# A change to a kernel

A Trainium2 kernel in raw Bass. Each change is traced through the code before it is run; then its result is given, and at the end why.

## The inputs

From the reference program:

~~~python
D_MODEL = 1024
BATCH = 1
SEQ = 512
DEPTH = 2
NSA_HEADS = 8
NSA_KV_HEADS = 2
NSA_GROUP = NSA_HEADS // NSA_KV_HEADS
HEAD_DIM = 64
ROPE_DIMS = HEAD_DIM // 4
ROPE_THETA = 500000.0
CMP_BLOCK = 32
CMP_STRIDE = 16
CMP_HIDDEN = 2 * HEAD_DIM
SLC_BLOCK = 64
SLC_TOPK = 16
WINDOW = 512
Q_BLOCK = 128
SLC_Q_CHUNK = 32
NSA_WIDTH = NSA_HEADS * HEAD_DIM
KV_WIDTH = NSA_KV_HEADS * HEAD_DIM
S5_WIDTH = 256
S5_GROUP_CH = 16
S5_GROUPS = S5_WIDTH // S5_GROUP_CH
S5_STATE = 64
N_BRANCHES = 2
N_EXPERT_GROUPS = 4
EXPERTS_PER_GROUP = 8
N_EXPERTS = N_EXPERT_GROUPS * EXPERTS_PER_GROUP
EXPERT_TOP_K = 2
EXPERT_FF = 512
MOE_BLOCK = 128
RMS_EPS = 1e-6
NEG_BIG = -1e30
IN_COLS = NSA_WIDTH + 6 * KV_WIDTH + 3 * NSA_HEADS + S5_WIDTH + N_BRANCHES * D_MODEL
kernel_name = 'hybrid_nsa_s5_hiermoe_trunk'
~~~

The reference program's inputs, by name, type and shape:

~~~text
x: float32 [1, 512, 1024]
positions: int32 [1, 512]
norm_mix: float32 [2, 1024]
norm_ffn: float32 [2, 1024]
w_in: float32 [2, 1024, 3608]
q_gain: float32 [2, 64]
k_gain: float32 [2, 64]
cmp_k_pos: float32 [2, 32, 64]
cmp_k_w1: float32 [2, 2048, 128]
cmp_k_w2: float32 [2, 128, 64]
cmp_v_pos: float32 [2, 32, 64]
cmp_v_w1: float32 [2, 2048, 128]
cmp_v_w2: float32 [2, 128, 64]
s5_a_re: float32 [2, 16, 64]
s5_a_im: float32 [2, 16, 64]
s5_log_dt: float32 [2, 16]
s5_b_re: float32 [2, 16, 64, 16]
s5_b_im: float32 [2, 16, 64, 16]
s5_c_re: float32 [2, 16, 16, 64]
s5_c_im: float32 [2, 16, 16, 64]
s5_d: float32 [2, 256]
s5_glu: float32 [2, 256, 512]
proj_nsa: float32 [2, 512, 1024]
proj_s5: float32 [2, 256, 1024]
w_out: float32 [2, 1024, 1024]
router_group: float32 [2, 1024, 4]
router_group_bias: float32 [2, 4]
router_expert: float32 [2, 1024, 32]
router_expert_bias: float32 [2, 32]
expert_gate: float32 [2, 32, 1024, 512]
expert_up: float32 [2, 32, 1024, 512]
expert_down: float32 [2, 32, 512, 1024]
~~~

## The kernel

This version passes the check below. Parts that the changes do not touch are left out, as marked.

~~~python
from contextlib import ExitStack
import itertools
import numpy as np
import concourse.bass as bass
from concourse import mybir
F32 = mybir.dt.float32
I32 = mybir.dt.int32
BF16 = mybir.dt.bfloat16
ALU = mybir.AluOpType
ACT = mybir.ActivationFunctionType
AX = mybir.AxisListType
P = 128
D = 1024
S = 512
NT = S // P
KD = D // P
DEPTH = 2
HEADS = 8
KVH = 2
GRP = HEADS // KVH
DH = 64
HALF = 8
NCMP = 31
CSTR = 16
CBLK = 32
NST = 8
SCH = 16
S5L = 4
S5J = S // S5L
CH = 2 * SCH
NE = 32
# ... lines 32 to 37 stand in the diff
BIG = 1e30
SCALE = DH ** -0.5
C_Q, C_KC, C_KS, C_G, C_U, C_GA, C_GS = 0, 512, 768, 1280, 1304, 1560, 2584
CW = 256
TWO_PI = 2 * np.pi
PI_1 = 6.28125
PI_2 = float(np.float32(np.float64(int((TWO_PI - PI_1) * 2 ** 21)) / 2 ** 21))
PI_3 = float(np.float32(TWO_PI - PI_1 - PI_2))
PI_MAX = 3.1415925
ROUND = 12582912.0
GATES = [0, 1, 2, 3, 8, 9, 10, 11, 12, 13, 14, 15, 4, 5, 6, 7]
CHUNKS = ([("w_in", C_Q, KD, CW), ("w_in", C_Q + CW, KD, CW), ("w_in", C_KS, KD, CW), ("w_in", C_U, KD, CW),
           ("w_in", C_KC, KD, CW)]
          + [("w_in", C_GA + CW * (g // 2), KD, CW) for g in GATES[::2]]
          + [("proj_s5", 0, 2, D), ("proj_nsa", 0, 4, 512), ("proj_nsa", 512, 4, 512)])
# ... lines 53 to 59 left out
GROUPS += [("hid", 0), ("hid", 1), ("cmp", 0), ("cmp", 1), ("tkc", 0)]
# ... lines 61 to 64 left out
FILL = [("gate", i) for i in GATES[:7]] + [("z", m) for m in range(4)] + [("gate", i) for i in GATES[7:]]
FIDX = {g: i for i, g in enumerate(FILL)}
FLEN = [KD if g[0] == "gate" else 2 for g in FILL]
# ... lines 68 to 87 left out
def trunk(nc, a, out):
    with ExitStack() as ctx:
        def sb(name, shape, dt=F32):
            return ctx.enter_context(nc.sbuf_tensor(name, shape, dt))
        sems = {"mix": [], "exp": []}
        def sem(name, part="mix"):
            s = ctx.enter_context(nc.semaphore(name))
            if part:
                sems[part].append(s)
            return s
        x = sb("x", [P, NT, D])
        h = sb("h", [P, NT, D])
        hT = sb("hT", [P, KD, S])
        raw = h
        mergedT = hT
        spare_slot = sb("spare_slot", [P, KD * FF])
# ... lines 104 to 106 left out
        def view(at_kb, *shape):
            n = int(np.prod(shape))
            v = arena[:, int(at_kb * KB):int(at_kb * KB) + n]
            names = "abcd"[:len(shape)]
            if len(shape) == 1:
                return v
            return v.rearrange(f"p ({' '.join(names)}) -> p {' '.join(names)}", **dict(zip(names, shape)))
        slots = [spare_slot] + [view(k, KD * FF) for k in (114, 0, 16, 32, 48, 64, 80)]
        slots += [hT.rearrange("p k s -> p (k s)"), h.rearrange("p t d -> p (t d)")]
        NSLOT = len(slots)
        BODY = 8
        LOADS = 6 * BODY
        KINDS = ("gate", "up", "down")
        def uses(s):
            return len(range(s, LOADS, NSLOT))
        def last_load(s):
            return s + NSLOT * (uses(s) - 1)
# ... lines 124 to 134 stand in the diff
        share_b = spare_slot[:, NT * P:2 * NT * P].rearrange("p (t c) -> p t c", t=NT)
        shareT = spare_slot[:, 2 * NT * P:3 * NT * P].rearrange("p (t c) -> p t c", t=NT)
        ring = [view(8 * i, KD * CW) for i in range(NRING)]
        gates = view(32, 16, S)
        qT = view(64, GRP, S)
        kT = view(72, 2, S)
        w_last = view(64, KD, CW + 24)
        k2 = view(76, 2, KVH + 1, S // 2)
        w1 = view(82, 2, 16, P)
        prob = view(76, 2, GRP, S)
        pT = view(92, 4, S)
        oT = view(100, GRP, S)
        lb = view(100, 2, NST, S5L, CH)
# ... lines 148 to 157 left out
        sT = view(110, 2, S)
        rot_c, rot_s = (view(114 + 4 * i, NST, S5J) for i in range(2))
        zval, zsig = (view(114 + 4 * i, 2, S) for i in range(2))
        gT = view(122, 2, S)
        sq = view(122, D)
        spare = spare_slot
        w_glu = spare[:, D:2 * D].rearrange("p (k n) -> p k n", k=2)
        bbt = spare[:, 2 * D:2 * D + 512].rearrange("p (i t c) -> p i t c", i=4, t=NST)
        sbm = spare[:, 2 * D + 512:2 * D + 768].rearrange("p (i t c) -> p i t c", i=2, t=NST)
        toep = spare[:, 0:D].rearrange("p (t i c) -> p t i c", t=NST, i=S5L)
        cT = spare[:, 2 * D + 768:2 * D + 1280].rearrange("p (i k n) -> p i k n", i=2, k=2)
        dmat = spare[:, 2 * D + 1280:2 * D + 1536].rearrange("p (t c) -> p t c", t=NST)
        rtmp = spare[:, 2 * D:2 * D + 384].rearrange("p (i g d) -> p i g d", i=4, g=12)
# ... lines 171 to 178 stand in the diff
        causal = h[:, 0, 0:P]
        before = h[:, 2, 0:P]
        before_h = sb("before_h", [P, P], BF16)
        ones_h = sb("ones_h", [P, P], BF16)
        member = sb("member", [P, NT, NE], BF16)
        iota_i = h[:, 3, 0:P].bitcast(I32)
        iota_f = sb("iota_f", [P, P])
        row_f = sb("row_f", [P, NT, 2])
        cmpmask = h[:, 1, 0:NT * (NCMP + 1)].rearrange("p (t c) -> p t c", t=NT)
        ident_h = sb("ident_h", [P, P], BF16)
        causal_h = sb("causal_h", [P, P], BF16)
        half_i = view(125, 2).bitcast(I32)
        cmpmask_h = sb("cmpmask_h", [P, NT, NCMP + 1], BF16)
        some = sb("some", [P, 1])
        row_i = view(129.5, NT, 2).bitcast(I32)
        desc = sb("desc", [P, NE])
# ... lines 195 to 201 left out
        g_mix = sb("g_mix", [P, KD])
        g_ffn = sb("g_ffn", [P, KD])
# ... lines 204 to 206 left out
        w_r = sb("w_r", [P, KD, NR])
        b_r = sb("b_r", [P, NR])
# ... lines 209 to 216 left out
        stat = sb("stat", [P, 3, 4])
        qstat = sb("qstat", [P, 3, 66])
        hb = sb("hb", [P, 2])
        kcT = sb("kcT", [P, NCMP + 1])
        nbias = sb("nbias", [P, 2, GRP])
        rsum = sb("rsum", [P, 2, GRP])
        rscale = sb("rscale", [P, 2, GRP])
        rs = sb("rs", [P, 12, NT])
        place = sb("place", [P, 9, NT, 2])
        w_far = sb("w_far", [P, NT, 2])
        w_near = sb("w_near", [P, NT, 2])
        table = sb("table", [P, 2, P], I32)
        slot_tok = sb("slot_tok", [P, 1], I32)
# ... lines 230 to 237 stand in the diff
        bank = ctx.enter_context(nc.psum_tensor("bank", [P, 8, 512], F32))
        x_in = sem("x_in", None)
        pool_const = sem("pool_const", None)
        dve_const = sem("dve_const", None)
        rope_angle = sem("rope_angle", None)
        rope_done = sem("rope_done", None)
        left_mix = sem("left_mix", None)
        left_exp = sem("left_exp", None)
        mix_clear = sem("mix_clear", None)
        exp_clear = sem("exp_clear", None)
        pe_left = sem("pe_left", None)
        x_tile = [sem(f"x_tile{t}", None) for t in range(NT)]
        exp_chain = sem("exp_chain", "exp")
# ... lines 251 to 258 left out
        norm = {}
        for n in ("sums", "mean", "root", "h", "tr", "hT"):
            norm["mix", n] = sem(f"mix_{n}")
        for n in ("sums", "mean", "root", "rstd", "h"):
            norm["ffn", n] = sem(f"ffn_{n}")
# ... lines 264 to 301 left out
        x_mixed = sem("x_mixed")
# ... lines 303 to 309 left out
        slots_ready = sem("slots_ready")
        table_mm = sem("table_mm")
        table_ready = sem("table_ready", "exp")
        shares_ready = sem("shares_ready", "exp")
        shares_turned = sem("shares_turned", "exp")
        shares_copied = sem("shares_copied", "exp")
        y_blank = sem("y_blank", "exp")
        y_near = sem("y_near", "exp")
        r_exp_in = sem("r_exp_in")
        r_exp = sem("r_exp")
        prefix_mm = sem("prefix_mm")
        rounds_ready = sem("rounds_ready", "exp")
        slot_in = [sem(f"slot_in{i}", "exp") for i in range(NSLOT)]
# ... lines 323 to 329 stand in the diff
        rows_in = sem("rows_in", "exp")
        xt_done = sem("xt_done", "exp")
        xg_ready = sem("xg_ready", "exp")
        silu_done = sem("silu_done", "exp")
        act_ready = sem("act_ready", "exp")
        at_done = sem("at_done", "exp")
        at_ready = sem("at_ready", "exp")
        y_ready = sem("y_ready", "exp")
        y_out = sem("y_out", "exp")
        half_done = sem("half_done", "exp")
        comb_step = sem("comb_step", "exp")
        y_tok = [sem(f"y_tok{i}", "exp") for i in range(NT)]
        act_chain = sem("act_chain")
# ... lines 343 to 348 left out
        def last_use(c):
# ... lines 350 to 355 left out
            return merge_mm, KD // 2 if c == 14 else KD
# ... lines 357 to 365 left out
            def do(self, ins):
                self(ins)
                self.sync()
        def wait_reg(eng, s, value):
            eng.wait_ge(s, value)
            eng.sem_inc(tick, 1)
# ... lines 372 to 375 left out
        def lay(name, l):
            ap = a[name]
            if len(ap.shape) == 2:
                return ap[bass.ds(l, 1), :].rearrange("o n -> (o n)")
            if len(ap.shape) == 3:
                return ap[bass.ds(l, 1), :, :].rearrange("o m n -> (o m) n")
            return ap[bass.ds(l, 1), :, :, :].rearrange("o g m n -> (o g) m n")
        block = ctx.enter_context(nc.Block())
        @block.gpsimd
        def _(pool):
# ... lines 386 to 390 left out
            step(pool.memset(ident[:, :], 0.0))
# ... lines 392 to 398 left out
            step(pool.affine_select(out=ident[:, :], in_=ident[:, :], compare_op=ALU.not_equal, fill=1.0,
# ... lines 400 to 411 left out
            step(pool.tensor_copy(ident_h[:, :], ident[:, :]))
            step(pool.tensor_copy(causal_h[:, :], causal[:, :]))
            step(pool.tensor_copy(cmpmask_h[:, :, :], cmpmask[:, :, :]))
            step(pool.tensor_copy(before_h[:, :], before[:, :]))
            step(pool.tensor_copy(iota_f[:, :], iota_i))
            step(pool.tensor_copy(row_f[:, :, :], row_i))
            assert n[0] == N_POOL
            pool.sem_inc(mix_clear, 1)
            pool.sem_inc(exp_clear, 1)
            with pool.Fori(0, DEPTH) as l:
                for i in range(2):
                    pool.memset(k2[:, i, KVH, :], 0.0).then_inc(cpos_zero, 1)
                pool.wait_ge(cpos_zero, 2)
                pool.wait_ge(mix_in, N_MIX_IN)
# ... lines 426 to 440 stand in the diff
                    pool.sem_clear(s)
                pool.sem_inc(mix_clear, 1)
                pool.wait_ge(y_blank, 32)
# ... lines 444 to 450 stand in the diff
                    wait_reg(pool, y_ready, it * 2 + 4)
                    pool.tensor_copy(slot_row[:, :], table[:, 0, bass.ds(it, 1)]).then_inc(row_copied, 1)
                    wait_reg(pool, row_copied, it + 1)
                    scatter(slot_row[:, :])
                    wait_reg(pool, y_out, it * 16 + 16)
                    pool.sem_inc(yslot_free, 1)
                wait_reg(pool, y_ready, earlier * 2 + 2 * (PAIRS - 2) + 4)
                pool.tensor_copy(slot_row[:, :], table[:, 0, bass.ds(earlier + (PAIRS - 2), 1)]).then_inc(row_copied, 1)
                wait_reg(pool, row_copied, earlier + (PAIRS - 1))
                scatter(slot_row[:, :])
                wait_reg(pool, y_out, earlier * 16 + 16 * (PAIRS - 1))
                pool.sem_inc(yslot_free, 1)
                wait_reg(pool, rows_in, earlier * 16 + 16 * PAIRS)
                pool.dma_reset()
                wait_reg(pool, left_exp, l * 4 + 4)
                for s in sems["exp"]:
# ... lines 467 to 469 left out
        def _(sp):
            for t in range(NT):
                sp.dma_start(x[:, t, :], a["x"][0][P * t:P * t + P, :]).then_inc(x_tile[t], 16)
            with sp.Fori(0, DEPTH) as l:
# ... lines 474 to 500 left out
                for g in range(2):
                    small(s5_in, sa[DH * g:DH * g + DH, 2, :], dts[g:g + 1, :].broadcast_to([DH, NST]))
# ... lines 503 to 518 left out
                small(route_in, w_r[:, :, 4:NR], lay("router_expert", l).rearrange("(k p) n -> p k n", p=P))
                small(route_in, b_r[:, 0:4], lay("router_group_bias", l).partition_broadcast(P))
                small(route_in, b_r[:, 4:NR], lay("router_expert_bias", l).partition_broadcast(P))
# ... lines 522 to 529 left out
                def load(i, pair):
                    kind = KINDS[i % 6 // 2]
                    src = a["expert_" + kind][bass.ds(l * NE + 2 * pair + i % 2, 1), :, :]
# ... lines 533 to 544 left out
                sp.wait_ge(merged, KD)
# ... lines 546 to 582 left out
        def _(pe):
# ... lines 584 to 586 left out
            def turn(t):
                pe.wait_ge(norm["mix", "h"], t + 1)
                for q in range(2):
                    i = 2 * t + q
                    if i >= 4:
                        pe.wait_ge(norm["mix", "hT"], i - 3)
                    for k in range(4):
                        m = pe.transpose(bank[:, 4 + i % 4, P * k:P * k + P],
                                         h[:, t, P * (4 * q + k):P * (4 * q + k) + P], ident[:, :])
                    m.then_inc(norm["mix", "tr"], 1)
# ... lines 597 to 601 left out
            def fill(n):
                for _ in range(n):
# ... lines 604 to 606 left out
                    kind, m = FILL[i]
                    if k == 0 and i:
                        pe.wait_ge(fill_evac, i)
                    if kind == "gate":
# ... lines 611 to 620 left out
            def group(g):
# ... lines 622 to 625 left out
                kind = g[0]
                if kind == "tok" and g[1] == 2:
                    pe.wait_ge(norm["mix", "hT"], 2 * g[2] + 2)
                if kind == "u":
                    w = chunk(3)
                    r = mm(b, [(w[:, k, P * g[1]:P * g[1] + P], hT[:, k, :]) for k in range(KD)])
                elif kind in ("kc", "vc"):
                    w = chunk(4)
                    o = P * (kind == "vc")
                    r = mm(b, [(w[:, k, o:o + P], hT[:, k, :]) for k in range(KD)])
                elif kind == "tok" and g[1] == 5:
                    pe.wait_ge(last_in, 16)
                    r = mm(b[:, 0:CW + 24], [(hT[:, k, P * g[2]:P * g[2] + P], w_last[:, k, :]) for k in range(KD)])
                elif kind == "tok":
                    w = chunk(g[1] - 2)
                    r = mm(b[:, 0:CW], [(hT[:, k, P * g[2]:P * g[2] + P], w[:, k, :]) for k in range(KD)])
                elif kind == "hid":
# ... lines 643 to 658 left out
                elif kind == "cmp":
                    pe.wait_ge(pj_evac, GIDX[("hid", g[1])] + 1)
# ... lines 661 to 663 left out
                elif kind == "tq":
                    t = g[1]
                    pe.wait_ge(qk_ready, t + 1)
                    for k in range(GRP):
                        r = pe.transpose(b[:, P * k:P * k + P], qn[:, t, P * k:P * k + P], ident[:, :])
                elif kind == "tk":
                    t = g[1]
                    for k in range(2):
                        o = 512 + 256 * k
                        r = pe.transpose(b[:, P * k:P * k + P], raw[:, t, o:o + P], ident[:, :])
                elif kind == "tkc":
                    pe.wait_ge(kcn_ready, 1)
                    r = pe.transpose(b[:, 0:NCMP], kcn[0:NCMP, :], ident[0:NCMP, 0:NCMP])
                r.then_inc(pj_done, 1)
            def s5_step(g):
                kind = g[0]
                if kind == "s5c":
                    pe.wait_ge(c_placed, 2)
                    for i in range(2):
                        for k in range(2):
                            c = P * (2 * i + k)
                            r = pe.transpose(bank[:, S5B, c:c + P], scm[:, i, k, :], ident[:, :])
                    r.then_inc(s5_tr, 1)
                elif kind == "s5l":
                    pe.wait_ge(lb_ready, 1)
                    pe.wait_ge(s5_mat, 2)
                    for i in range(2):
                        for k in range(2):
                            for j in range(4):
                                r = pe.transpose(bank[:, S5B + 2 * i + k, P * j:P * j + P],
                                                 lb[:, i, 4 * k + j, :, :].rearrange("p a b -> p (a b)"), ident[:, :])
                            r.then_inc(s5_tr, 1)
                elif kind == "s5k":
# ... lines 697 to 703 left out
                elif kind == "s5v":
# ... lines 705 to 745 left out
            def values(n):
# ... lines 747 to 751 left out
                def turn_tile(kt):
# ... lines 753 to 755 left out
                    for i in range(4):
                        if kt == 0:
                            pe.wait_ge(p_ready, 4 * n + i + 1)
                        r = pe.transpose(bank[0:w, 4 + kt % 2, P * i:P * i + P],
                                         prob[:, n % 2, i, P * kt:P * kt + w], ident[:, :])
# ... lines 761 to 779 left out
            def merge():
                ws = chunk(13)
                for m in range(KD):
# ... lines 783 to 789 left out
            def out_part(t, c, k0, k1):
                i = 2 * t + c
                if k0 == 0:
                    pe.wait_ge(w_o_in[c], 16)
                    if i >= 2:
                        pe.wait_ge(x_mixed, i - 1)
                for k in range(k0, k1):
                    r = pe.matmul(bank[:, c, :], mergedT[:, k, P * t:P * t + P], w_o[:, k, 512 * c:512 * c + 512],
                                  start=(k == 0), stop=(k == KD - 1))
                if k1 == KD:
                    r.then_inc(out_mm, 1)
            def turn_x(t, c):
                pe.wait_ge(x_mixed, 2 * t + c + 1)
                if t:
                    pe.wait_ge(xt_copied, 2 * (t - 1) + c + 1)
                for k in range(4):
                    r = pe.transpose(bank[:, 4 + c, P * k:P * k + P], x[:, t, 512 * c + P * k:512 * c + P * k + P], ident[:, :])
                r.then_inc(xt_turned, 1)
            def logits(t, c):
# ... lines 809 to 813 left out
                for k in range(4 * c, 4 * c + 4):
                    r = pe.matmul(bank[:, 6 + t % 2, 0:NR], xT[:, t % 2, k, :], w_r[:, k, :], start=(k == 0), stop=(k == KD - 1))
                if c:
                    r.then_inc(logit_mm, 1)
            def prefix(t):
                pe.wait_ge(member_ready, t + 1)
                dst = bank[:, 6 + t % 2, 64:64 + NE]
# ... lines 821 to 823 left out
                if t == NT - 1:
                    for i in range(NT):
                        r = pe.matmul(bank[:, 6 + t % 2, 96:96 + NE], ones_h[:, :], member[:, i, :],
# ... lines 827 to 834 left out
            def project_out_and_route():
                pe.wait_ge(merged, KD)
                for t in range(NT):
# ... lines 838 to 845 left out
                    out_part(t, 0, 6, KD)
# ... lines 847 to 849 left out
                    out_part(t, 1, 3, KD)
                    if t:
                        tabulate(t - 1)
                t = NT - 1
                turn_x(t, 0)
                turn_x(t, 1)
                logits(t, 0)
                logits(t, 1)
                prefix(t)
                tabulate(t)
            def experts():
                pe.wait_ge(rounds_ready, 1)
                nb = pe.value_load(rounds[0:1, 0:1], min_val=1, max_val=MAXR)
                earlier = pe.value_load(rounds[0:1, 1:2], min_val=0, max_val=PAIRS * (MAXR - 1))
# ... lines 864 to 870 stand in the diff
                    for k in range(n):
                        for e in range(2):
                            r = pe.matmul(dst[CAP * e:CAP * e + CAP, :], moving[:, k, CAP * e:CAP * e + CAP],
                                          slot_of(first + e)[:, k, cols], start=(k == 0), stop=(k == n - 1))
                    return r
                def pair(pp, base, last):
                    it = base + pp
                    def landed(first):
# ... lines 879 to 885 stand in the diff
                    both(bank[:, 3, :], xg, 6 * pp + 2, slice(0, FF), KD).then_inc(up_free, 1)
                    if last:
                        pe.wait_ge(shares_ready, 1)
                        for t in range(NT):
                            r = pe.transpose(bank[:, 7, P * t:P * t + P], share[:, t, :], ident[:, :])
                        r.then_inc(shares_turned, 1)
                    else:
                        wait_reg(pe, rows_in, it * 16 + 32)
                        turn_rows()
                    wait_reg(pe, act_ready, it + 1)
                    for f in range(KF):
                        r = pe.transpose(bank[:, 6, P * f:P * f + P], hid[:, f:FF:KF], ident[:, :])
                    r.then_inc(at_done, 1)
                    wait_reg(pe, at_ready, it + 1)
                    landed(6 * pp + 4)
                    for half in range(2):
                        wait_reg(pe, y_ready, it * 2 + (1 + half))
                        r = both(bank[:, 4 + half, :], actT, 6 * pp + 4, slice(512 * half, 512 * half + 512), KF)
# ... lines 904 to 922 left out
            with pe.Fori(0, DEPTH) as l:
# ... lines 924 to 934 left out
                pe.wait_ge(norm["mix", "hT"], 2 * NT)
# ... lines 936 to 950 left out
                group(("hid", 0))
# ... lines 952 to 970 left out
                leave(pe, left_mix)
                enter(pe, exp_clear, l)
                experts()
                leave(pe, left_exp)
                pe.sem_inc(pe_left, 1)
        @block.scalar
        def _(act):
            def square(l, t):
                act.wait_ge(x_tile[t], 16 * (l + 1))
                if t:
                    act.wait_ge(norm["mix", "sums"], t)
                act.activation(squares, x[:, t, :], ACT.Square, accum_out=stat[:, 0, t:t + 1])\
                   .then_inc(norm["mix", "sums"], 1)
# ... lines 984 to 1007 stand in the diff
                b = bank[:, i % NBANK, :]
                kind = g[0]
                if kind == "u":
                    for j in range(4):
                        for i in range(S5L):
                            r = act.activation(us5[CH * (S5L - 1 - i):CH * (S5L - i), 4 * g[1] + j, :],
                                               b[CH * j:CH * j + CH, i:S:S5L], ACT.Copy)
                elif kind in ("kc", "vc"):
                    o = 1 if kind == "vc" else 0
                    for hh in range(KVH):
                        rows = slice(DH * hh, DH * hh + DH)
                        for e in range(2):
                            r = act.activation(k2[DH * e:DH * e + DH, o, hh, :], b[rows, e:S:2], ACT.Copy)
                elif kind == "tok":
                    if g[1] == 5:
                        act.activation(gsig[:, g[2], :], b[:, CW:CW + 24], ACT.Copy).then_inc(ng_copied, 1)
                    r = act.activation(raw[:, g[2], CW * (g[1] - 2):CW * (g[1] - 1)], b[:, 0:CW], ACT.Copy)
                elif kind == "hid":
                    act.activation(hb[:, g[1]:g[1] + 1], b[:, KVH * NCMP:KVH * NCMP + 1], ACT.Copy).then_inc(act_chain, 1)
# ... lines 1027 to 1029 left out
                elif kind == "cmp":
                    r = act.activation((kcraw if g[1] == 0 else vcs)[0:NCMP, :], b[0:NCMP, 0:P], ACT.Copy)
                elif kind == "tq":
                    r = act.activation(qT[:, :, P * g[1]:P * g[1] + P], b.rearrange("p (g t) -> p g t", g=GRP), ACT.Copy,
                                       scale=-SCALE)
                elif kind == "tk":
                    r = act.activation(kT[:, :, P * g[1]:P * g[1] + P],
                                       b[:, 0:2 * P].rearrange("p (g t) -> p g t", g=2), ACT.Copy)
                elif kind == "tkc":
                    r = act.activation(kcT[:, 0:NCMP], b[:, 0:NCMP], ACT.Copy)
# ... lines 1040 to 1044 left out
            def evac_fill(i):
                act.wait_ge(fill_done, i + 1)
                kind, m = FILL[i]
                if kind == "gate":
                    r = act.activation(gates[:, m, :], bank[:, FB, :], ACT.Tanh, scale=0.5)
                elif m < 2:
                    r = act.activation(zval[:, m, :], bank[:, FB, :], ACT.Copy, scale=0.5)
                else:
                    r = act.activation(zsig[:, m - 2, :], bank[:, FB, :], ACT.Tanh, scale=0.5)
# ... lines 1054 to 1059 left out
            def exp(n, i):
# ... lines 1061 to 1065 left out
                act.activation(prob[:, n % 2, i, 0:nk], bank[:, i, 0:nk], ACT.Exp, scale=-1.0,
                               bias=nbias[:, n % 2, i:i + 1], accum_out=rsum[:, n % 2, i:i + 1])\
                   .then_inc(exp_done, 1)
            def evac_prob(n, kt):
# ... lines 1070 to 1074 left out
                act.activation(pT[0:w, c % 4, :], bank[0:w, 4, :], ACT.Copy).then_inc(evac_act, 1)
            def evac_heads(n):
                qt, gp, br = UNITS[n]
                act.wait_ge(pv_done, first_tr(n + 1))
                act.activation(oT[:, 2 * gp:2 * gp + 2, P * qt:P * qt + P],
                               bank[:, 6, 0:2 * P].rearrange("p (g t) -> p g t", g=2), ACT.Copy)\
# ... lines 1081 to 1084 left out
            act.dma_start(pos_i[0:NCMP, NT:NT + 1],
                          a["positions"][0, CBLK - 1:S].rearrange("(c o) -> c o", o=1)[0:(NCMP - 1) * CSTR + 1:CSTR, :],
                          allow_slow_non_contiguous=True).then_inc(x_in, 16)
            for l in range(DEPTH):
# ... lines 1089 to 1117 left out
                act.activation(gsig.rearrange("p t n -> p (t n)"), gsig.rearrange("p t n -> p (t n)"), ACT.Tanh, scale=0.5)\
# ... lines 1119 to 1126 left out
                evac(("hid", 0))
                evac(("hid", 1))
# ... lines 1129 to 1137 left out
                for i in range(4):
                    exp(0, i)
                for n in range(len(UNITS)):
# ... lines 1141 to 1145 left out
                    for i in range(4):
                        if n + 1 < len(UNITS):
                            exp(n + 1, i)
# ... lines 1149 to 1152 left out
                for i in fills_ending(2 * len(UNITS)):
                    evac_fill(i)
                enter(act, exp_clear, l)
                for t in range(NT):
                    ffn_norm(t)
                act.wait_ge(r_exp_in, 1)
                act.activation(rs[:, 8:12, :].rearrange("p g t -> p t g"), lg[:, :, 0:4], ACT.Exp).then_inc(r_exp, 1)
                act.wait_ge(r_exp_in, 2)
                act.activation(rs[:, 7, :], rs[:, 6, :], ACT.Exp).then_inc(r_exp, 1)
                leave(act, left_mix)
                act.wait_ge(rounds_ready, 1)
                nb = act.value_load(rounds[0:1, 0:1], min_val=1, max_val=MAXR)
                act.sem_inc(y_ready, 2)
# ... lines 1166 to 1172 stand in the diff
                    wait_reg(act, yslot_free, it + 1)
                    act.activation(yslot[:, 0:512], bank[:, 4, :], ACT.Copy).then_inc(y_ready, 1)
                    wait_reg(act, down_free, it + 1)
                    act.activation(yslot[:, 512:1024], bank[:, 5, :], ACT.Copy).then_inc(y_ready, 1)
                leave(act, left_exp)
        @block.vector
        def _(dve):
            TT, TS, STT = dve.tensor_tensor, dve.tensor_scalar, dve.scalar_tensor_tensor
            def bc(ap, n):
                shape = list(ap.shape)
                return ap.unsqueeze(len(shape)).broadcast_to(shape + [n])
            def mid(ap, n):
                p, m = ap.shape
                return ap.unsqueeze(1).broadcast_to([p, n, m])
            def reduce_angle(link, src, k, sin_in, cos_in, last):
                link.do(TS(k, src, 1.0 / TWO_PI, ROUND, ALU.mult, ALU.add))
                link.do(TS(k, k, ROUND, None, ALU.subtract))
                link.do(STT(sin_in, k, -PI_1, src, ALU.mult, ALU.add))
                link.do(STT(sin_in, k, -PI_2, sin_in, ALU.mult, ALU.add))
                link.do(STT(sin_in, k, -PI_3, sin_in, ALU.mult, ALU.add))
# ... lines 1193 to 1203 left out
            for i in range(NE):
                m = dve.memset(desc[:, i:i + 1], float(NE - i))
            m.then_inc(dve_const, 1)
            for i in range(8):
                m = dve.memset(thr[:, i:i + 1], float(CAP * (i + 1)))
# ... lines 1209 to 1221 left out
            for l in range(DEPTH):
# ... lines 1223 to 1225 left out
                def normalise():
                    dve.wait_ge(gain_in, 16)
                    for t in range(NT + 1):
                        if t < NT:
                            col = slice(t, t + 1)
                            dve.wait_ge(norm["mix", "sums"], t + 1)
                            TS(stat[:, 1, col], stat[:, 0, col], 1.0 / D, EPS, ALU.mult, ALU.add).then_inc(norm["mix", "mean"], 1)
                            dve.wait_ge(norm["mix", "root"], t + 1)
                            do(dve.reciprocal(stat[:, 0, col], stat[:, 2, col]))
                            TS(h[:, t, :], x[:, t, :], stat[:, 0, col], None, ALU.mult).then_inc(norm["mix", "h"], 1)
                        if t:
                            for i in range(2 * t - 2, 2 * t):
                                q = i % 2
                                dve.wait_ge(norm["mix", "tr"], i + 1)
                                TT(hT[:, 4 * q:4 * q + 4, P * (t - 1):P * t],
                                   bank[:, 4 + i % 4, :].rearrange("p (k t) -> p k t", k=4),
                                   bc(g_mix[:, 4 * q:4 * q + 4], P), ALU.mult).then_inc(norm["mix", "hT"], 1)
# ... lines 1243 to 1262 left out
                do(dve.reciprocal(v(DEN), v(DEN)))
# ... lines 1264 to 1279 left out
                def spread(ap, n):
                    p, m, q = ap.shape
                    return ap.unsqueeze(2).broadcast_to([p, m, n, q])
# ... lines 1283 to 1322 left out
                link(TT(dmat[0:CH], ident[0:CH, 0:CH].unsqueeze(1).broadcast_to([CH, NST, CH]), bc(sd[0:CH, :], CH), ALU.mult))
# ... lines 1324 to 1340 left out
                def double(k, src):
                    link(TT(v(T1), ts(src), ts(src), ALU.mult))
                    do(STT(ts(k), tc(src), 2.0, ts(src), ALU.mult, ALU.mult))
# ... lines 1344 to 1363 left out
                def chunk_scan():
# ... lines 1365 to 1374 left out
                    for t in range(NST):
                        dec = decay[:, t:t + 1].broadcast_to([P, S5J])
# ... lines 1377 to 1390 left out
                def sums_qk(t):
                    if t < NT:
                        rows, cols, width, src = slice(0, P), slice(16 * t, 16 * t + 16), D, raw[:, t, :]
# ... lines 1394 to 1402 left out
                    do(dve.reciprocal(qstat[:, 0, cols], qstat[:, 2, cols]))
                def turned(x, rows, col, slot):
# ... lines 1405 to 1409 left out
                    c, s = (y.broadcast_to(list(x1.shape)) for y in tab)
# ... lines 1411 to 1424 left out
                def norm_qk(t):
# ... lines 1426 to 1428 left out
                    rk = r[:, 8:16].rearrange("p (b g) -> p b g", b=2)[:, :, 0:2].unsqueeze(3).broadcast_to([P, 2, 2, DH])
# ... lines 1430 to 1435 left out
                    do(TT(K, K, k_gain[:, :].unsqueeze(1).unsqueeze(1).broadcast_to([P, 2, 2, DH]), ALU.mult))
# ... lines 1437 to 1454 left out
                def gate_s5():
                    dve.wait_ge(fill_evac, FIDX[("z", 3)] + 1)
                    for m in range(2):
                        STT(sT[:, m, :], zsig[:, m, :], 1.0, zval[:, m, :], ALU.add, ALU.mult).then_inc(sT_ready, 1)
# ... lines 1459 to 1465 left out
                def weigh(n):
# ... lines 1467 to 1470 left out
                    do(dve.reciprocal(s, rsum[:, n % 2, :]))
# ... lines 1472 to 1495 left out
                for m in range(KD):
                    dve.wait_ge(merge_mm, m + 1)
                    o = 2 * (m % 2)
                    link(STT(gates[:, m, :], gates[:, m, :], 1.0, bank[:, o, :], ALU.add, ALU.mult))
                    do(STT(gates[:, 8 + m, :], gates[:, 8 + m, :], 1.0, bank[:, o + 1, :], ALU.add, ALU.mult))
                    TT(mergedT[:, m, :], gates[:, m, :], gates[:, 8 + m, :], ALU.add).then_inc(merged, 1)
                V = lambda i: rs[:, i, :]
                FIRST, RANK, ROUND_, PAIR, B_, A_, H64, T0_, T1_ = range(9)
                def mix_in_x(t, c):
                    dve.wait_ge(out_mm, 2 * t + c + 1)
                    xv = x[:, t, 512 * c:512 * c + 512]
                    STT(xv, bank[:, c, :], 0.5, xv, ALU.mult, ALU.add).then_inc(x_mixed, 1)
                def rstd(t):
                    dve.wait_ge(norm["ffn", "sums"], 2 * t + 2)
# ... lines 1510 to 1522 stand in the diff
                        do(dve.tensor_reduce(first, rt[:, 4, 0:n], AX.X, ALU.max))
                    first_max(L[:, 0:4], 4, rs[:, 0, t:t + 1], rs[:, 1, t:t + 1])
                    do(TS(rt[:, 0, 0:4], desc[:, 0:4], rs[:, 1, t:t + 1], 1.0, ALU.is_equal, ALU.subtract))
                    do(STT(g4(rt[:, 1, :]), bc(rt[:, 0, 0:4], 8), BIG, g4(L[:, 4:NR]), ALU.mult, ALU.add))
                    for k in range(2):
                        first = place[:, FIRST, t, k:k + 1]
                        first_max(rt[:, 1, :], NE, rs[:, 2 + k, t:t + 1], first)
                        do(TS(rt[:, 2 + k, :], desc[:, :], first, None, ALU.is_equal))
                        if k == 0:
                            do(STT(rt[:, 1, :], rt[:, 2, :], -3 * BIG, rt[:, 1, :], ALU.mult, ALU.add))
                    TT(member[:, t, :], rt[:, 2, :], rt[:, 3, :], ALU.add).then_inc(member_ready, 1)
                def assign(t):
                    pl = lambda i: place[:, i, t, :]
                    do(TS(pl(T0_), pl(FIRST), -0.5, (NE - 0.5) / 2, ALU.mult, ALU.add))
                    do(TS(pl(T0_), pl(T0_), ROUND, None, ALU.add))
                    do(TS(pl(PAIR), pl(T0_), ROUND, None, ALU.subtract))
                    do(STT(pl(T0_), pl(PAIR), 2.0, pl(FIRST), ALU.mult, ALU.add))
                    do(TS(pl(H64), pl(T0_), -float(CAP), float(CAP * NE), ALU.mult, ALU.add))
# ... lines 1541 to 1543 left out
                    for k in range(2):
                        link(TT(rt[:, 4 + k, :], rt[:, 2 + k, :], bank[:, 6 + t % 2, 64:64 + NE], ALU.mult))
                    link.sync()
                    do(dve.tensor_reduce(pl(RANK), rt[:, 4:6, :], AX.X, ALU.add))
                    do(TS(pl(T0_), pl(RANK), -(CAP - 1) / 2, 1.0 / CAP, ALU.add, ALU.mult))
                    do(TS(pl(T0_), pl(T0_), ROUND, None, ALU.add))
                    do(TS(pl(ROUND_), pl(T0_), ROUND, None, ALU.subtract))
                    link(STT(pl(A_), pl(ROUND_), float(PAIRS), pl(PAIR), ALU.mult, ALU.add))
                    do(STT(pl(T1_), pl(ROUND_), -float(CAP), pl(RANK), ALU.mult, ALU.add))
# ... lines 1553 to 1561 left out
                do(TT(w_r[:, :, :], w_r[:, :, :], bc(g_route[:, :], NR), ALU.mult))
                dve.sem_inc(route_w, 1)
                for t in range(NT):
                    if t:
                        rstd(t - 1)
# ... lines 1567 to 1571 left out
                rstd(NT - 1)
                choose(NT - 1)
                assign(NT - 1)
                do(dve.tensor_reduce(cnt[:, 8:9], bank[:, 6 + (NT - 1) % 2, 96:96 + NE], AX.X, ALU.max))
# ... lines 1576 to 1583 left out
                dve.sem_inc(xg_ready, 1)
                dve.tensor_copy(rounds[:, :], cnt[:, 10:12]).then_inc(rounds_ready, 1)
                for t in range(NT):
                    link(TS(lg[:, t, 0:4], lg[:, t, 0:4], rs[:, 0, t:t + 1], None, ALU.subtract))
                link.sync()
                dve.sem_inc(r_exp_in, 1)
                do(TT(V(6), V(3), V(2), ALU.subtract))
                dve.sem_inc(r_exp_in, 1)
                dve.wait_ge(r_exp, 2)
                do(dve.tensor_reduce(V(1), rs[:, 8:12, :].rearrange("p g t -> p t g"), AX.X, ALU.add))
                do(dve.reciprocal(V(1), V(1)))
                do(TS(V(4), V(7), 1.0, None, ALU.add))
                do(dve.reciprocal(V(4), V(4)))
                do(TT(V(4), V(4), V(1), ALU.mult))
                do(TT(V(5), V(4), V(7), ALU.mult))
                wk = rs[:, 4:6, :].rearrange("p k t -> p t k")
                do(STT(w_near[:, :, :], place[:, A_, :, :], cnt[:, 12:13], wk, ALU.is_equal, ALU.mult))
                do(TT(w_far[:, :, :], wk, w_near[:, :, :], ALU.subtract))
# ... lines 1602 to 1621 stand in the diff
                for t in range(NT):
                    for k, dst in enumerate((share, share_b)):
                        late(TS(dst[:, t, :], iota_f[:, :], place[:, B_, t, k:k + 1], w_near[:, t, k:k + 1],
                                ALU.is_equal, ALU.mult))
                late.sync()
                late.do(TT(share, share, share_b, ALU.add))
                dve.sem_inc(shares_ready, 1)
                gated(earlier + (PAIRS - 1))
                dve.wait_ge(shares_turned, 1)
                dve.tensor_copy(shareT.rearrange("p t c -> p (t c)"), bank[:, 7, :]).then_inc(shares_copied, 1)
                for t in range(NT):
                    dve.wait_ge(y_tok[t], 16)
                    for k in range(2):
                        if k:
                            dve.wait_ge(comb_step, 2 * t + 1)
                        STT(x[:, t, :], ytok[t][:, k, :], w_far[:, t, k:k + 1], x[:, t, :], ALU.mult, ALU.add)\
# ... lines 1638 to 1650 left out
def kernel(**inputs):
# ... lines 1652 to 1657 left out
    for name in _INS:
# ... lines 1659 to 1662 left out
        aps[name] = nc.dram_tensor(f"in_{name}", v.shape, _mybir.dt.from_np(v.dtype), kind="ExternalInput").ap()
    out = nc.dram_tensor("out_0", (1, 512, 1024), _mybir.dt.float32, kind="ExternalOutput").ap()
# ... lines 1665 to 1667 left out
~~~

## The check

Each version is built for the chip and then run in the instruction-level simulator with its race detector on. The run must end, and the outputs must be finite and agree with the reference within bounds. A version can fail by a data race, a semaphore race, a deadlock, NaN or inf, wrong values, a read of memory that it has not written, or a refusal by the build. The simulator fills memory that was never written with NaN and refuses most reads of bytes that still belong to an earlier tile.

## Change 1, to the kernel above

~~~diff
--- before.py
+++ after.py
@@ -32,6 +32,7 @@
 FF = 512
 KF = FF // P
 CAP = 64
+NROOT = 16
 PAIRS = NE // 2
 NR = 4 + NE
 EPS = 1e-6
@@ -124,11 +125,10 @@
         def slot_of(i):
             return slots[i % LOADS % NSLOT].rearrange("p (k n) -> p k n", k=KF if KINDS[i % 6 // 2] == "down" else KD)
         squares = view(100, D)
-        xrow = view(96, D)
-        xg = view(100, KD, 2 * CAP)
-        hid = view(104, FF)
-        actT = view(106, KF, P)
-        silu = view(108, FF)
+        xg = view(96, KD, 2 * CAP)
+        xrow = view(100, D + NROOT)
+        hid = view(104.25, FF)
+        actT = view(106.25, KF, P)
         yslot = view(110, D)
         ytok = [slots[8 + t // 2].rearrange("p (t k d) -> p t k d", t=2, k=2)[:, t % 2] for t in (2, 3, 0, 1)]
         share = spare_slot[:, 0:NT * P].rearrange("p (t c) -> p t c", t=NT)
@@ -171,8 +171,10 @@
         gsig = spare[:, 3840:3840 + 24 * NT].rearrange("p (t n) -> p t n", t=NT)
         w_o = view(64, KD, D)
         xT = view(96, 2, KD, P)
-        rt = view(104, 8, NE)
-        lg = view(105, NT, NR)
+        rt = view(104.25, 8, NE)
+        lg = view(105.25, NT, NR)
+        row_root = view(106, NT, NROOT)
+        junk = view(112, 512)
         slot_hot = view(107, 2, 2, P)
         pair_hot = view(109, 2, 2, P)
         ident = sb("ident", [P, P])
@@ -230,8 +232,9 @@
         slot_row = sb("slot_row", [P, 1], I32)
         g_route = sb("g_route", [P, KD])
         halves = sb("halves", [P, 2, NT])
+        slot_root = halves[:, 0, 0:1]
         MAXR = S // CAP
-        h_rows = nc.dram_tensor("h_rows", (S, D), F32, kind="Internal").ap()
+        x_rows = nc.dram_tensor("x_rows", (S, D + NROOT), F32, kind="Internal").ap()
         y_rows = nc.dram_tensor("y_rows", (2 * S, D), F32, kind="Internal").ap()
         cnt = sb("cnt", [P, 13])
         rounds = sb("rounds", [P, 2], I32)
@@ -323,7 +326,7 @@
         gate_free = sem("gate_free", "exp")
         up_free = sem("up_free", "exp")
         down_free = sem("down_free", "exp")
-        h_out = sem("h_out", "exp")
+        x_out = sem("x_out", "exp")
         slot_copied = sem("slot_copied", "exp")
         row_copied = sem("row_copied", "exp")
         yslot_free = sem("yslot_free", "exp")
@@ -426,15 +429,15 @@
                 for i in range(2):
                     pool.tensor_copy(k2[:, i, KVH, 0:CSTR], cpos[:, i, :]).then_inc(cpos_ready, 1)
                 def gather(idx):
-                    pool.indirect_dma_start(xrow, None, h_rows[:, :], bass.IndirectOffsetOnAxis(ap=idx, axis=0),
+                    pool.indirect_dma_start(xrow, None, x_rows[:, :], bass.IndirectOffsetOnAxis(ap=idx, axis=0),
                                             bounds_check=S - 1, oob_is_err=False).then_inc(rows_in, 16)
                 def scatter(idx):
                     pool.indirect_dma_start(y_rows[:, :], bass.IndirectOffsetOnAxis(ap=idx, axis=0), yslot, None,
                                             bounds_check=2 * S - 1, oob_is_err=False).then_inc(y_out, 16)
                 pool.wait_ge(table_ready, 1)
-                pool.wait_ge(h_out, 16 * NT)
+                pool.wait_ge(x_out, 32 * NT)
                 gather(table[:, 1, 0:1])
-                pool.wait_ge(xg_ready, 3)
+                pool.wait_ge(xg_ready, 4)
                 gather(table[:, 1, 1:2])
                 wait_reg(pool, left_mix, l * 4 + 4)
                 for s in sems["mix"]:
@@ -444,7 +447,7 @@
                 pool.wait_ge(rounds_ready, 1)
                 earlier = pool.value_load(rounds[0:1, 1:2], min_val=0, max_val=PAIRS * (MAXR - 1))
                 with pool.Fori(0, earlier + (PAIRS - 2)) as it:
-                    wait_reg(pool, xg_ready, it * 2 + 5)
+                    wait_reg(pool, xg_ready, it * 3 + 7)
                     pool.tensor_copy(slot_tok[:, :], table[:, 1, bass.ds(it + 2, 1)]).then_inc(slot_copied, 1)
                     wait_reg(pool, slot_copied, it + 1)
                     gather(slot_tok[:, :])
@@ -864,7 +867,7 @@
                 def turn_rows():
                     for k in range(KD):
                         r = pe.transpose(bank[:, k // 4, P * (k % 4):P * (k % 4) + P],
-                                         xrow[:, P * k:P * k + P], ident[:, :])
+                                         xrow[:, k:D:KD], ident[:, :])
                         if k % 4 == 3:
                             r.then_inc(xt_done, 1)
                 def both(dst, moving, first, cols, n):
@@ -879,7 +882,7 @@
                         for i in (first, first + 1):
                             s = i % NSLOT
                             wait_reg(pe, slot_in[s], base * (16 * uses(s) // BODY) + 16 * (i // NSLOT + 1))
-                    wait_reg(pe, xg_ready, it * 2 + 3)
+                    wait_reg(pe, xg_ready, it * 3 + 4)
                     landed(6 * pp)
                     both(bank[:, 2, :], xg, 6 * pp, slice(0, FF), KD).then_inc(gate_free, 1)
                     landed(6 * pp + 2)
@@ -984,24 +987,25 @@
             def root(t):
                 act.wait_ge(norm["mix", "mean"], t + 1)
                 act.activation(stat[:, 2, t:t + 1], stat[:, 1, t:t + 1], ACT.Sqrt).then_inc(norm["mix", "root"], 1)
+            def ffn_square(t, c):
+                act.wait_ge(x_mixed, 2 * t + c + 1)
+                act.activation(junk, x[:, t, 512 * c:512 * c + 512], ACT.Square, accum_out=halves[:, c, t:t + 1])\
+                   .then_inc(norm["ffn", "sums"], 1)
             def ffn_norm(t):
+                ffn_square(t, 0)
+                act.wait_ge(norm["ffn", "sums"], 2 * t + 1)
+                ffn_square(t, 1)
+                act.dma_start(x_rows[P * t:P * t + P, 0:D], x[:, t, :]).then_inc(x_out, 16)
                 for c in range(2):
                     act.wait_ge(xt_turned, 2 * t + c + 1)
                     if t >= 2:
                         act.wait_ge(logit_mm, t - 1)
                     act.activation(xT[:, t % 2, 4 * c:4 * c + 4, :].rearrange("p k t -> p (k t)"), bank[:, 4 + c, :], ACT.Copy)\
                        .then_inc(xt_copied, 1)
-                for c in range(2):
-                    act.wait_ge(x_mixed, 2 * t + c + 1)
-                    act.activation(h[:, t, 512 * c:512 * c + 512], x[:, t, 512 * c:512 * c + 512], ACT.Square,
-                                   accum_out=halves[:, c, t:t + 1]).then_inc(norm["ffn", "sums"], 1)
                 act.wait_ge(norm["ffn", "mean"], t + 1)
                 act.activation(stat[:, 2, t:t + 1], stat[:, 1, t:t + 1], ACT.Sqrt).then_inc(norm["ffn", "root"], 1)
                 act.wait_ge(norm["ffn", "rstd"], t + 1)
-                act.activation(h[:, t, :].rearrange("p (k q) -> p k q", k=KD), x[:, t, :].rearrange("p (q k) -> p k q", k=KD),
-                               ACT.Copy, scale=stat[:, 0, t:t + 1]).then_inc(norm["ffn", "h"], 1)
-                act.wait_ge(norm["ffn", "h"], t + 1)
-                act.dma_start(h_rows[P * t:P * t + P, :], h[:, t, :]).then_inc(h_out, 16)
+                act.dma_start(x_rows[P * t:P * t + P, D:D + NROOT], row_root[:, t, :]).then_inc(x_out, 16)
             def evac(g):
                 i = GIDX[g]
                 act.wait_ge(pj_done, i + 1)
@@ -1166,7 +1170,7 @@
                 act.sem_inc(yslot_free, 1)
                 with act.Fori(0, nb * PAIRS) as it:
                     wait_reg(act, gate_free, it + 1)
-                    act.activation(silu, bank[:, 2, :], ACT.Silu).then_inc(silu_done, 1)
+                    act.activation(hid, bank[:, 2, :], ACT.Silu, scale=slot_root).then_inc(silu_done, 1)
                     wait_reg(act, at_done, it + 1)
                     act.activation(actT.rearrange("p a b -> p (a b)"), bank[:, 6, :], ACT.Copy).then_inc(at_ready, 1)
                     wait_reg(act, half_done, it + 1)
@@ -1510,13 +1514,13 @@
                     do(TT(stat[:, 1, t:t + 1], halves[:, 0, t:t + 1], halves[:, 1, t:t + 1], ALU.add))
                     TS(stat[:, 1, t:t + 1], stat[:, 1, t:t + 1], 1.0 / D, EPS, ALU.mult, ALU.add).then_inc(norm["ffn", "mean"], 1)
                     dve.wait_ge(norm["ffn", "root"], t + 1)
-                    dve.reciprocal(stat[:, 0, t:t + 1], stat[:, 2, t:t + 1]).then_inc(norm["ffn", "rstd"], 1)
+                    dve.reciprocal(row_root[:, t, :], stat[:, 2, t:t + 1].broadcast_to([P, NROOT])).then_inc(norm["ffn", "rstd"], 1)
                     dve.wait_ge(norm["ffn", "rstd"], t + 1)
                 def choose(t):
                     L = lg[:, t, :]
                     g4 = lambda ap: ap.rearrange("p (g e) -> p g e", g=4)
                     dve.wait_ge(logit_mm, t + 1)
-                    do(STT(L, bank[:, 6 + t % 2, 0:NR], stat[:, 0, t:t + 1], b_r[:, :], ALU.mult, ALU.add))
+                    do(STT(L, bank[:, 6 + t % 2, 0:NR], row_root[:, t, 0:1], b_r[:, :], ALU.mult, ALU.add))
                     def first_max(src, n, top, first):
                         do(dve.tensor_reduce(top, src, AX.X, ALU.max))
                         do(STT(rt[:, 4, 0:n], src, top, desc[:, 0:n], ALU.is_equal, ALU.mult))
@@ -1602,20 +1606,27 @@
                 leave(dve, left_mix)
                 dve.wait_ge(rounds_ready, 1)
                 earlier = dve.value_load(rounds[0:1, 1:2], min_val=0, max_val=PAIRS * (MAXR - 1))
+                def root_rows():
+                    dve.tensor_copy(slot_root, xrow[:, D:D + 1]).then_inc(xg_ready, 1)
                 def gain_rows(q):
                     TT(xg[:, 4 * q:4 * q + 4, :], bank[:, q, :].rearrange("p (k c) -> p k c", k=4),
                        bc(g_ffn[:, 4 * q:4 * q + 4], P), ALU.mult).then_inc(xg_ready, 1)
                 for q in range(2):
                     dve.wait_ge(xt_done, q + 1)
+                    if q == 0:
+                        root_rows()
                     gain_rows(q)
                 def gated(it):
                     wait_reg(dve, silu_done, it + 1)
                     wait_reg(dve, up_free, it + 1)
-                    TT(hid, silu, bank[:, 3, :], ALU.mult).then_inc(act_ready, 1)
+                    STT(hid, bank[:, 3, :], slot_root, hid, ALU.mult, ALU.mult).then_inc(act_ready, 1)
                 with dve.Fori(0, earlier + (PAIRS - 1)) as it:
                     gated(it)
                     for q in range(2):
                         wait_reg(dve, xt_done, it * 2 + (q + 3))
+                        if q == 0:
+                            wait_reg(dve, act_ready, it + 1)
+                            root_rows()
                         gain_rows(q)
                 late = Chain(dve, exp_chain)
                 wait_reg(dve, down_free, earlier + (PAIRS - 1))
~~~

### Trace

1. The diff, in order.
   - `NROOT = 16` is new.
   - Arena views: `xg` moves to 96, `xrow` to 100 with 1040 columns, `hid` to 104.25, `actT` to 106.25; `silu` goes.
   - `rt` moves to 104.25 and `lg` to 105.25; `row_root` (106) and `junk` (112) are new.
   - `slot_root` aliases `halves[:, 0, 0:1]`; DRAM `h_rows` becomes `x_rows`, 1040 wide; `h_out` becomes `x_out`.
   - Pool: `x_out` 32*NT; `xg_ready` 4 and `it * 3 + 7`.
   - PE: `turn_rows` reads `xrow[:, k:D:KD]`; the wait becomes `it * 3 + 4`.
   - ACT: `ffn_square` into `junk`, moved before the xT copies; two DMAs per tile; the normalised `h` write goes; Silu writes `hid` with `scale=slot_root`.
   - DVE: reciprocal into `row_root`; `choose` reads it; `root_rows` is new; `gated` becomes an STT.

2. Views, in KiB per partition, taking a view unit as 1 KiB (256 fp32). `xg` has 1024 floats: 96 to 100. `xrow` has 1040: 100 to 104.0625. `hid`: 104.25 to 106.25. `actT`: 106.25 to 108.25. `yslot`: 110 to 114. In the routing phase `xT` is 96 to 104, `rt` 104.25 to 105.25, `lg` (144 floats) 105.25 to 105.8125, `row_root` (64 floats) 106 to 106.25, `slot_hot` 107 to 109, `pair_hot` 109 to 111, `junk` 112 to 114. Within each phase nothing overlaps. Slot 1 starts at 114 and slot 7 ends at 96, so weight loads stay clear.

3. Overlaps across phases. `junk` covers the second half of `sT` (110 to 114), and `row_root` lies in `oT` (100 to 108). Could PE still be reading those? `ffn_square(0, 0)` waits `x_mixed` 1, hence `out_mm` 1, which PE issues after `pe.wait_ge(merged, KD)`; DVE raises `merged` only after `merge_mm`. The merge has finished, and `row_root` is written later still.

4. First gather into `xrow`, over `xT` slot 1 (t = 1 and 3). Pool waits `table_ready` and `x_out` 128. The table depends on `choose(3)`, which waits `logit_mm` 4, so the `xT` reads are over. Eight DMAs of 16 give exactly 128, and only the full count is awaited, which suits the Trainium skill's DMA engine page: partial counts say nothing about which bytes have landed.

5. Does `hid` overwrite live `rt`, `lg` or `row_root`? The first Silu waits `gate_free` 1; PE raises it after `xg_ready` 4, which DVE reaches after its routing work and after `dve.wait_ge(r_exp, 2)`, covering ACT's read of `lg`. The `row_root` DMA reads are covered by `x_out`. Ordered.

6. `xg_ready` by hand. DVE: `sem_inc` gives 1, `root_rows` 2, `gain_rows(0)` 3, `gain_rows(1)` 4. Pool's second gather waits 4; by then DVE has passed `xt_done` 2, so PE has read all of `xrow`, and the root copy has completed. PE pair 0 waits 4. DVE trip 0 adds three: 7, which Pool trip 0 and PE pair 1 (3+4) await. Middle trip 5: total 4+18 = 22, Pool `5*3+7` = 22, PE pair 6 `6*3+4` = 22. With E the value `earlier`, the last DVE trip E+14 ends at 4+3(E+15); the last PE pair, E+15, waits the same number. All agree.

7. Who orders `slot_root`? In the loop `root_rows` comes after `wait_reg(dve, act_ready, it + 1)`, so the previous STT's scalar read is complete, and that STT had waited `silu_done`, so ACT's scale read is over too. The next reader, Silu, waits `gate_free`, behind PE's `xg_ready` wait, which includes the copy. Is the same-engine read-after-write into the next `gated` safe? The skill's Vector engine page warns that a `[P, 1]` scalar read straight after its write is stale without a semaphore. Here `silu_done` of the next pair is raised only after that chain, so the wait exists. The aliased `halves` cell was read by `rstd(0)` long before, and ACT rewrites it only in the next layer.

8. `hid` in place. ACT writes it, DVE waits `silu_done` and multiplies elementwise onto the same addresses, PE waits `act_ready`. Next trip's Silu follows ACT's `at_done` wait, so PE's transposes have finished. The STT has one PSUM input, `bank[:, 3, :]`, and one SBUF tensor plus an SBUF scalar; that is legal.

9. Deadlock in the reordered `ffn_norm`? The copy for c = 0 now needs `x_mixed` 2t+2 first. For t < 3 the printed PE order turns a tile after its own `out_part` calls: the tail shows `turn_x` of tile 3 after the loop, and `tabulate(t - 1)` shows the one-tile lag; part of the loop is left out. `out_part(t, 0)` needs `x_mixed` 2t-1 and `out_part(t, 1)` needs 2t, both raised before `rstd(t - 1)`. DVE's `rstd(t - 1)` needs only ACT's squares, copies and Sqrt. The last tile needs `x_mixed` 8, available before `rstd(3)`. No cycle appears in the printed lines.

10. `junk` is rewritten by ACT. Between c = 0 and c = 1 stands `sums` 2t+1; between tiles stands `mean`, which DVE raises after `sums` 2t+2. Against the earlier layer's scatter from `yslot`, Pool awaited `y_out` before `exp_clear`.

11. The DMA of `x` follows the `x_mixed` 2t+2 wait. `x` is next written by the combine, after outputs that depend on a gather, itself after `x_out`. Closed.

12. Values. The old row stored x at column 128k+q from index 8q+k; the new `xrow[:, k:D:KD]` takes 8q+k, 128 items, stopping short of column 1024. The root multiplies gate inside Silu and up in the STT, per slot partition; this equals normalising before the matmuls. `reciprocal` of a broadcast [P, 1] fills 16 equal columns and column D is read.

13. Could empty slots read unwritten root bytes? Rows skipped by the bounds check leave `xrow` as it was: columns 0 to 1023 hold `xT`, and 104 to 104.0625 hold `oT`, written on all 128 partitions by `evac_heads`. So the bytes are finite, and later stale rows hold earlier tokens or still those bytes.

14. Removed `norm["ffn", "h"]` increments: the only printed wait on it is removed as well. The SP lines that load into the `h` slot are left out; nothing printed waits on it, and ACT no longer writes or reads `h` there.

15. Weighing: every printed count, overlap and scalar dependency closes. The riskiest new access is the `slot_root` rewrite between pairs, closed by `wait_reg(dve, act_ready, it + 1)` and by PE's `it * 3 + 4`. A pass is forecast; what doubt remains concerns the unprinted slot-load waits.

Verdict before the run: it passes the check (chance of passing: 83 in 100).

### Result

The version passed the check.

## Why change 1 passed

A near version failed with a data race:

~~~text
RaceCondition: Single-core race (core 0)
WRITE(halves) without proper synchronization with prior op READ(halves) which is DVE instruction #837, but this WRITE is only synchronized with DVE instructions through #836.
Prior Instruction I-7475 : DVE TensorScalarPtr out=[dt.float32@arena_set+26688:[[33280, 128], [1, 512]]] in=[dt.float32@bank_set+1536:[[4096, 128], [1, 512]], dt.float32@halves_set:[[8, 128], [1, 1]], dt.float32@arena_set+26688:[[33280, 128], [1, 512]]] op0=AluOpType.mult reverse0=False op1=AluOpType.mult reverse1=False apply_transpose=False is_tensor_scalar_addr=False is_scalar_tensor_tensor=True is_tensor_tensor_scan=False negate_second_output=False  update:S[act_ready]++1
[cut]
~~~

From that version to this one:

~~~diff
--- before.py
+++ after.py
@@ -1626,4 +1626,5 @@
                         wait_reg(dve, xt_done, it * 2 + (q + 3))
                         if q == 0:
+                            wait_reg(dve, act_ready, it + 1)
                             root_rows()
                         gain_rows(q)
~~~

`slot_root` is a single cell, `halves[:, 0, 0:1]`, rewritten for every pair. `gated(it)` reads it as the scalar of `STT(hid, bank[:, 3, :], slot_root, hid, ALU.mult, ALU.mult)`, and `root_rows()` overwrites it in the same trip on the same engine. `xt_done` cannot order the two: in `pair`, PE runs `turn_rows()` before `wait_reg(pe, act_ready, it + 1)`, so `xt_done` may rise while the STT is still reading. The line that holds is `wait_reg(dve, act_ready, it + 1)`, which waits for that STT's own completion increment.

The near version lacks only this line. Its message names a READ of `halves` by the STT that updates `act_ready`, and a WRITE ordered only through DVE #836, one short of #837. The writer is not printed; it is likely the `tensor_copy` of `root_rows`.

The deciding rule follows from the message together with the one-line repair: the checker does not take DVE program order as ordering a write after an earlier DVE read. The Trainium skill's Vector engine page measures only same-engine read-after-write as stale, so chip harm from this write-after-read is not run.

ACT's earlier scale read is covered by `silu_done`, and the next Silu waits through `gate_free` for PE's `it * 3 + 4`.

The trace in hindsight. Step 7 decided it: it asked who orders `slot_root` and closed on `wait_reg(dve, act_ready, it + 1)`, the line whose absence failed in the near version. Step 6's counts recompute: after trip 5, 4+18 = 22 for Pool and PE; the last PE pair E+15 waits 3E+49, as DVE reaches. Step 9 rested on left-out PE and DVE loop lines, and step 14 on left-out SP lines; the pass settles in the simulator both the deadlock doubt and the slot-load doubt of step 15.

To carry over. When a per-partition scalar cell is newly rewritten each trip on the engine that read it, look for a wait on the reader's own completion increment; check that a wait already there, such as one on another engine's progress, really follows that read.
